# A change to a kernel

A Trainium2 kernel in raw Bass. Each change is traced through the code before it is run; then its result is given, and at the end why.

## The inputs

From the reference program:

~~~python
D_MODEL = 1024
BATCH = 1
SEQ = 512
DEPTH = 1
DEC_BATCH = 1
DEC_SEQ = 512
PAST_LEN = 128
GRID_W = 64
ROPE_THETA = 10000.0
Q_BLOCK = 128
RMS_EPS = 1e-6
GQA_HEADS = 8
GQA_KV_HEADS = 2
GQA_HEAD_DIM = 64
MLA_HEADS = 8
MLA_Q_LORA = 256
MLA_KV_LORA = 128
MLA_NOPE = 64
MLA_ROPE = 32
MLA_V = 64
D_GQA_OUT = GQA_HEADS * GQA_HEAD_DIM
D_MLA_OUT = MLA_HEADS * MLA_V
D_MIX = D_GQA_OUT + D_MLA_OUT
IN_SPLITS = (
    GQA_HEADS * GQA_HEAD_DIM,
    GQA_KV_HEADS * GQA_HEAD_DIM,
    GQA_KV_HEADS * GQA_HEAD_DIM,
    MLA_Q_LORA,
    MLA_KV_LORA,
    MLA_ROPE,
)
D_IN = sum(IN_SPLITS)
N_EXPERTS = 16
CAPACITY_FACTOR = 2
D_FF_EXPERT = 1024
kernel_name = "hybrid_gqa_mla_ec_moe_encoder"
_drawn_inputs = setup_inputs
def setup_inputs(seed: int = 0) -> dict:
    key = jax.random.key(seed)
    ks = jax.random.split(key, 24)
    f32 = jnp.float32
    def nrm(k, shape, fan_in):
        return jax.random.normal(k, shape, f32) * (fan_in ** -0.5)
    def gain(k, n):
        return 1.0 + 0.02 * jax.random.normal(k, (n,), f32)
    return {
        'x_prompt': jax.random.normal(ks[0], (BATCH, SEQ, D_MODEL), f32),
        'x_sample': jax.random.normal(ks[1], (DEC_BATCH, DEC_SEQ, D_MODEL), f32),
        'norm_attn': gain(ks[2], D_MODEL),
        'w_in': nrm(ks[3], (D_MODEL, D_IN), D_MODEL),
        'gqa_q_norm': gain(ks[4], GQA_HEAD_DIM),
        'gqa_k_norm': gain(ks[5], GQA_HEAD_DIM),
        'mla_q_a_norm': gain(ks[6], MLA_Q_LORA),
        'mla_w_uq': nrm(ks[7], (MLA_Q_LORA, MLA_HEADS * (MLA_NOPE + MLA_ROPE)), MLA_Q_LORA),
        'mla_q_nope_norm': gain(ks[8], MLA_NOPE),
        'mla_q_pe_norm': gain(ks[9], MLA_ROPE),
        'mla_kv_a_norm': gain(ks[10], MLA_KV_LORA),
        'mla_w_ukv': nrm(ks[11], (MLA_KV_LORA, MLA_HEADS * (MLA_NOPE + MLA_V)), MLA_KV_LORA),
        'mla_k_nope_norm': gain(ks[12], MLA_NOPE),
        'mla_k_pe_norm': gain(ks[13], MLA_ROPE),
        'out_norm_a': gain(ks[14], D_GQA_OUT),
        'out_norm_b': gain(ks[15], D_MLA_OUT),
        'w_o': nrm(ks[16], (D_MIX, D_MODEL), D_MIX),
        'norm_ffn': gain(ks[17], D_MODEL),
        'w_router': nrm(ks[18], (D_MODEL, N_EXPERTS), D_MODEL),
        'w_gate': nrm(ks[19], (N_EXPERTS, D_MODEL, D_FF_EXPERT), D_MODEL),
        'w_up': nrm(ks[20], (N_EXPERTS, D_MODEL, D_FF_EXPERT), D_MODEL),
        'w_down': nrm(ks[21], (N_EXPERTS, D_FF_EXPERT, D_MODEL), D_FF_EXPERT),
    }
def setup_inputs(seed=0):
    import zlib
    import numpy as np
    out = dict(_drawn_inputs(seed))
    spreads = {}
    factors = {'gqa_q_norm': 4.338,
     'gqa_k_norm': 3.893,
     'mla_q_a_norm': 3.763,
     'mla_q_nope_norm': 4.543,
     'mla_q_pe_norm': 6.606,
     'mla_k_nope_norm': 4.623,
     'mla_k_pe_norm': 7.026,
     'out_norm_a': 4.165,
     'out_norm_b': 4.308,
     'norm_ffn': 4.272}
    for name, (base, spread) in spreads.items():
        noise = np.random.default_rng([zlib.crc32(name.encode()), seed]).standard_normal(out[name].shape)
        drawn = base * np.exp(spread * noise) if base else spread * noise
        out[name] = __import__('jax').numpy.asarray(drawn.astype(out[name].dtype))
    for name, factor in factors.items():
        out[name] = (out[name] * factor).astype(out[name].dtype)
    return out
~~~

## The kernel

This version passes the check below. Parts that the changes do not touch are left out, as marked.

~~~python
from contextlib import ExitStack
import numpy as np
import concourse.bass as bass
from concourse import mybir
F32 = mybir.dt.float32
F32R = mybir.dt.float32r
U32 = mybir.dt.uint32
ALU = mybir.AluOpType
ACT = mybir.ActivationFunctionType
AX = mybir.AxisListType
P = 128
BANK = 512
EPS = 1e-6
SETS, SEQ, D = 2, 512, 1024
GRID_W, ROPE_THETA = 64, 10000.0
TS = SEQ // P
T = SETS * TS
KD = D // P
QH, KVH, HD = 8, 2, 64
MH, Q_LORA, KV_LORA, NOPE, PE_D, VD = 8, 256, 128, 64, 32, 64
QK = NOPE + PE_D
# ... lines 22 to 26 left out
D_IN = C_KPE + PE_D
UQ = MH * QK
UKV = MH * (NOPE + VD)
K_NOPE = MH * NOPE
KV_ROW = K_NOPE + PE_D + MH * VD
HEADS = QH + MH
GROUP = QH // KVH
EXPERTS, FF = 16, 1024
CAP = 2 * SEQ // EXPERTS
# ... lines 36 to 41 left out
SQUARE, QUARTERS = 32, 4
# ... lines 43 to 62 left out
class Phase:
# ... lines 64 to 67 left out
    def sem(self, name):
        self.sems.append(self.nc.alloc_semaphore(f"{name}_{self.suffix}"))
        return self.sems[-1]
# ... lines 71 to 74 left out
class Steps:
    def __init__(self, engine, sem):
        self.engine, self.sem, self.n = engine, sem, 0
# ... lines 78 to 80 left out
    def wait(self):
        self.engine.wait_ge(self.sem, self.n)
def build(nc, a, out):
    x_dram = a["x"].rearrange("(t p) d -> t p d", p=P)
    out_rows = out.rearrange("(t p) d -> t p d", p=P)
    o_dram = nc.dram_tensor("attention_out", [T, P, KD, P], F32).ap()
    r_dram = nc.dram_tensor("reciprocal_sums", [SETS * HEADS // 2, 2, P, TS], F32).ap()
# ... lines 88 to 94 stand in the diff
        ps = ctx.enter_context(nc.psum_tensor("ps", [P, 8, BANK], F32))
        def banks(first, n):
            return ps[:, first:first + n, :].rearrange("p b c -> p (b c)")
        k = {}
# ... lines 99 to 106 left out
        assert nc.sbuf_base >= tables_at + CHUNK * 4
        k["gcol"] = sb("gcol", [P, G_ROWS])
        k["gattn"] = sb("gattn", [P, KD])
        k["invn"] = sb("invn", [P, STATS + 2 * MH])
        k["minus_half"] = sb("minus_half", [P, 16])
        k["row_part"] = sb("row_part", [P, SETS])
        k["gates"] = sb("gates", [PAIRED, 2, CAP])
        k["idx8"] = sb("idx8", [PAIRED, 2, CAP], U32)
        shared_at = (nc.sbuf_base + 63) // 64 * 64
        arena = shared_at + T * P * 4
        class Map:
            def __init__(self, at):
                self.at = at
            def __call__(self, name, shape, dt=F32):
                free = int(np.prod(shape[1:])) * 4
                t = nc.alloc_sbuf_tensor_at(name, shape, dt, offset=self.at)
                self.at += (free + 63) // 64 * 64
                return t
# ... lines 125 to 130 left out
        rows = Map(arena)
        pj = rows("pj", [P, TS, D_IN])
        q_rows = rows("q_rows", [P, TS, MH, QK])
        kv_rows = rows("kv_rows", [P, TS, KV_ROW])
# ... lines 135 to 160 left out
        wm = Map(weights_at)
# ... lines 162 to 172 left out
        end = nc.sbuf_usable_end // 64 * 64
        hl = Map(hi_lo_at)
        temps["xhi"] = [hl("xhi0", [P, KD, P], F32R), wm("xhi1", [P, KD, P], F32R)]
        temps["xlo"] = [hl("xlo0", [P, KD, P], F32R), wm("xlo1", [P, KD, P], F32R)]
        temps["xb"], temps["xT"] = wm("xb", [P, KD, QUARTERS, SQUARE]), wm("xT", [P, KD, P])
        assert wm.at <= end and tm.at <= weights_at
# ... lines 179 to 185 stand in the diff
        att["rows"] = [first_rows, (pj, q_rows, kv_rows)]
        att["hi"] = [[am(f"{n}hi{i}", [P, SEQ], F32R) for i in range(2)] for n in "qk"]
        att["lo"] = [[am(f"{n}lo{i}", [P, SEQ], F32R) for i in range(2)] for n in "qk"]
        assert am.at <= sq_at
        am = Map(sq_at)
        att["hi"][1].append(am("khi2", [P, SEQ], F32R))
        att["lo"][1].append(am("klo2", [P, SEQ], F32R))
        assert am.at <= gains_at
        am = Map(gains_at)
        att["nmax"] = am("nmax", [P, SETS * HEADS * TS])
        att["sum"] = am("psum", [P, SETS * HEADS * TS])
# ... lines 197 to 202 stand in the diff
        assert bm.at <= w_in_end, (bm.at, w_in_end)
        om = Map(weights_at)
        wo = {}
        wo["hi"] = om("wohi", [P, KD, D], F32R)
        wo["raw"] = Map(om.at)("woraw", [P, 4, D])
        om2 = Map(om.at)
        om = Map(w_in_end)
        wo["lo"] = om("wolo", [P, KD, D], F32R)
        wo["small"] = om("smallo", [P, 128])
        wo["wr"] = om("wr", [P, KD, EXPERTS])
        wo["aff"] = [om(f"aff{i}", [P, 64]) for i in range(2)]
# ... lines 214 to 219 stand in the diff
        wo["othi"], wo["otlo"] = [om2("othi0", [P, KD, P], F32R)], [om2("otlo0", [P, KD, P], F32R)]
        wo["sq"] = om2("sqo", [P, D])
        wo["othi"].append(om2("othi1", [P, KD, P], F32R))
        wo["otlo"].append(om2("otlo1", [P, KD, P], F32R))
        wo["x1"] = [om2(f"x1_{i}", [P, D]) for i in range(2)]
        wo["h2T"] = om2("h2T", [P, KD, P])
        assert om2.at <= w_in_end
# ... lines 227 to 230 left out
        assert om3.at <= sq_at
# ... lines 232 to 235 left out
        assert om3.at <= weights_at, (om3.at - weights_at)
        mm = Map(arena)
# ... lines 238 to 253 left out
        mm.at = w_in_end
# ... lines 255 to 264 left out
        wo_loaded = ctx.enter_context(nc.semaphore("wo_loaded"))
# ... lines 266 to 268 left out
def project(phase, a, x_dram, k, tp, w, att, pj, q_rows, kv_rows, w_raw, uq_raw, ukv_raw, ps, banks, pj_dram, q_dram, kv_dram):
# ... lines 270 to 284 left out
    sem = phase.sem
# ... lines 286 to 288 left out
    w_loaded, u_loaded = [sem(f"w_loaded{i}") for i in range(KD)], sem("u_loaded")
# ... lines 290 to 295 left out
        sem(n) for n in ("lat_done", "proj_done", "row_copied", "row_squared"))
# ... lines 297 to 302 left out
    pj_stored, mla_stored = [sem(f"pj_stored{i}") for i in range(TS)], [sem(f"mla_stored{i}") for i in range(TS)]
    pj_back, mla_back = sem("pj_back"), sem("mla_back")
# ... lines 305 to 307 left out
    def sync_program(sp):
        def load_x(t):
            sp.dma_start(x[t % 2][:], x_dram[t]).then_inc(x_loaded[t % 2], 16)
        def load_blocks(t):
            rows = x_dram[t].rearrange("(q s) (c a r) -> a s c q r", s=SQUARE, a=P // SQUARE, r=SQUARE)
            for a in range(P // SQUARE):
                sp.dma_start(xb[a * SQUARE:(a + 1) * SQUARE], rows[a]).then_inc(xb_loaded, 16)
        load_x(0)
        for i in range(KD):
            if i == KD // 2:
                load_x(1)
            sp.dma_start(w_raw[:, i, :], a["w_in"][i * P:(i + 1) * P, :]).then_inc(w_loaded[i], 16)
        sp.dma_start(uq_raw[:], a["mla_w_uq"].rearrange("(k p) n -> p k n", p=P)).then_inc(u_loaded, 16)
        first = NOPE + VD
        sp.dma_start(ukv_raw[:, 0:UKV - first], a["mla_w_ukv"][:, first:UKV]).then_inc(u_loaded, 16)
        sp.dma_start(ukv_raw[:, UKV - first:UKV], a["mla_w_ukv"][:, 0:first]).then_inc(u_loaded, 16)
        for t in range(2, T):
# ... lines 325 to 331 left out
            load_x(t)
            u = t - TS
            if u >= 0:
# ... lines 335 to 343 stand in the diff
        sp.dma_start(pjB[:, :, 0:C_CQ], pj_dram).then_inc(pj_back, 16)
# ... lines 345 to 351 stand in the diff
            return col.unsqueeze(2).to_broadcast([P, n, m])
        def rotate(rows_ap, heads, rot, tab_ap, tmp):
            v = rows_ap.rearrange("p h (a b q) -> p h a b q", a=2, b=2)
            tv = tmp.rearrange("p (h a b q) -> p h a b q", h=heads, a=2, b=2)
            sin = tab_ap[:, 1, :].rearrange("p (a b q) -> p a b q", a=2, b=2)
            for b in range(2):
                for i in range(2):
                    steps.did(engine.tensor_tensor(tv[:, :, i, b, :], v[:, :, i, 1 - b, :],
                                                sin[:, i, b, :].unsqueeze(1).to_broadcast([P, heads, rot // 4]), ALU.mult))
            steps.wait()
            steps.did(engine.tensor_tensor(rows_ap, rows_ap, tab_ap[:, 0, :].unsqueeze(1).to_broadcast([P, heads, rot]), ALU.mult))
            steps.wait()
            return engine.tensor_tensor(rows_ap, rows_ap, tmp.rearrange("p (h c) -> p h c", h=heads), ALU.add)
        def row_norms(t):
            qk = pj[:, t % TS, 0:C_V].rearrange("p (h c) -> p h c", h=heads)
            engine.wait_ge(ra_done, t + 1)
            steps.did(engine.tensor_tensor(qk, qk, broadcast(rsa, heads, HD), ALU.mult))
            steps.wait()
        def rotate_keys_pe(t):
            kpe = pj[:, t % TS, C_KPE:D_IN].rearrange("p (h c) -> p h c", h=1)
            engine.wait_ge(c_normed, 3 * t + 3)
# ... lines 373 to 377 left out
        def rotate_keys(t):
# ... lines 379 to 381 left out
            engine.wait_ge(rows_ready, t + 1)
        def mla_parts(u):
            i = u % TS
            kn, q = kv_rows[:, i, 0:K_NOPE].rearrange("p (h c) -> p h c", h=MH), q_rows[:, i]
            def shared_keys():
                engine.wait_ge(kv_done, 3 * u + 3)
                steps.did(engine.tensor_copy(kv_rows[:, i, K_NOPE:K_NOPE + PE_D], pj[:, i, C_KPE:D_IN]))
            def keys():
                engine.wait_ge(rk_done, u + 1)
                steps.did(engine.tensor_tensor(kn, kn, broadcast(rsk, MH, NOPE), ALU.mult))
            def queries():
                engine.wait_ge(rb_done, u + 1)
                steps.did(engine.tensor_tensor(q[:, :, 0:NOPE], q[:, :, 0:NOPE], broadcast(rsb[:, 0:MH], MH, NOPE), ALU.mult))
            def queries_pe():
                steps.did(engine.tensor_tensor(q[:, :, NOPE:QK], q[:, :, NOPE:QK], broadcast(rsb[:, MH:2 * MH], MH, PE_D), ALU.mult))
                steps.wait()
                rotate(q[:, :, NOPE:QK], MH, PE_D, k["gqp"][:, i], ra[:, 0:MH * PE_D]).then_inc(mla_ready, 1)
                engine.wait_ge(mla_ready, u + 1)
            return shared_keys, keys, queries, queries_pe
        return row_norms, rotate_keys_pe, rotate_queries, rotate_keys, mla_parts
    def gpsimd_program(pool):
# ... lines 403 to 411 left out
        for b in range(QUARTERS):
            for n in range(SETS):
                pool.wait_ge(rows_set, 1 + SETS * b + n)
                pool.memset(k["row_part"][b * SQUARE:(b + 1) * SQUARE, n:n + 1], float(b + QUARTERS * n * SEQ)).then_inc(rows_set, 1)
        pool.wait_ge(rows_set, 1 + SETS * QUARTERS)
        pool.dma_start(k["invn"][:], a["invn"]).then_inc(const_loaded, 16)
        pool.wait_ge(w_loaded[KD - 2], 16)
        pool.dma_start(k["tab"][:], a["tab"].rearrange("(i p) c -> p i c", p=P)).then_inc(tables_loaded, 16)
        at = 0
# ... lines 421 to 424 left out
        def inverse_root(dst, src, scale, done):
            steps.did(pool.tensor_scalar(src, src, scale, EPS, ALU.mult, ALU.add))
            steps.wait()
            pool.tensor_tensor(dst, src, k["minus_half"][:, 0:src.shape[1]], ALU.pow).then_inc(done, 1)
# ... lines 429 to 554 left out
        for _ in range(9):
# ... lines 556 to 587 left out
    def scalar_program(act):
# ... lines 589 to 598 left out
        def split_weights():
            act.wait_ge(first_ready, 1)
            for i in range(KD):
                act.wait_ge(w_loaded[i], 16)
# ... lines 603 to 632 left out
        def latent_rows(t):
# ... lines 634 to 640 left out
            act.activation(pj[:, t % TS, C_CQ:D_IN], lat_ps, ACT.Copy, scale=rx[:, t:t + 1]).then_inc(lat_copied, 1)
# ... lines 642 to 659 left out
        def queries(u):
            act.wait_ge(uq_done, u + 1)
            if u >= TS:
                act.wait_ge(mla_stored[u - TS], 32)
# ... lines 664 to 670 left out
        def rows(t):
# ... lines 672 to 674 left out
            act.activation(pj[:, t % TS, 0:C_CQ], row_ps, ACT.Copy, scale=rx[:, t:t + 1]).then_inc(row_copied, 1)
# ... lines 676 to 678 left out
            act.activation(sq[:, 0:C_V], pj[:, t % TS, 0:C_V], ACT.Square).then_inc(row_squared, 1)
        def keys_values(u):
# ... lines 681 to 685 left out
            if u < LAST:
                act.activation(sqk[:].rearrange("p (h c) -> p h c", h=MH), nope, ACT.Square).then_inc(kv_done, 1)
            act.activation(kv_rows[:, u % TS, 0:K_NOPE].rearrange("p (h c) -> p h c", h=MH), nope, ACT.Copy).then_inc(kv_done, 1)
            act.activation(kv_rows[:, u % TS, K_NOPE + PE_D:KV_ROW].rearrange("p (h c) -> p h c", h=MH), value, ACT.Copy).then_inc(kv_done, 1)
# ... lines 690 to 726 left out
    def vector_program(dve):
# ... lines 728 to 766 left out
        def turn_blocks(t):
            dve.wait_ge(xb_loaded, 16 * (P // SQUARE) * (t - TURNED + 1))
# ... lines 769 to 788 left out
        def query_stats(u):
# ... lines 790 to 792 left out
            dve.tensor_reduce(ssb[:, MH:2 * MH], squares[:, :, NOPE:QK], AX.X, ALU.add).then_inc(stat_b, 1)
        def key_stats(u):
            dve.wait_ge(kv_done, 3 * u + 3 if u == LAST else 3 * u + 1)
            dve.tensor_reduce(ssk, sqk[:].rearrange("p (h c) -> p h c", h=MH), AX.X, ALU.add).then_inc(stat_k, 1)
# ... lines 797 to 809 left out
        for t in range(1, T):
# ... lines 811 to 836 left out
            elif t > 2:
# ... lines 838 to 840 left out
            if t == LAST:
                return row_stats, query_stats, key_stats, rb_done, rk_done
            mla_norms(t - 1)
            row_stats(t)
# ... lines 845 to 851 stand in the diff
    STEPS = 6
    ALL, HEAD_PAIRS = SETS * HEADS, SETS * HEADS // 2
    units = [(g, i) for g in range(ALL) for i in range(TS)]
    NU = len(units)
    qhi, khi = att["hi"]
    qlo, klo = att["lo"]
    paired = lambda kind, g: kind == "k" and g % HEADS >= QH + 2
    bare = lambda kind, g: kind == "k" and g % HEADS > QH
    second = lambda kind, g: g % 2 == 1 and (paired(kind, g) or kind == "q" and g % HEADS < QH)
    preps = []
    for g in range(ALL):
        h = g % HEADS
        if (h >= QH or h % GROUP == 0) and not second("k", g):
            preps.append(("k", g))
        if paired("k", g) and not second("k", g):
# ... lines 867 to 873 stand in the diff
        buffer_of[g] = h // GROUP if h < QH else 0 if h % 2 == 0 else 2 - (h - QH) // 2 % 2
        if ("k", g) in prep_index and buffer_of[g] in last_head:
            freed[g] = TS * (last_head[buffer_of[g]] + 1)
        last_head[buffer_of[g]] = g
    due = {}
    for kind, g in preps:
        late = kind == "q" and ("k", g) in prep_index and not second("k", g)
        due.setdefault(max(0, TS * (g - 1 - second("k", g) * (kind == "k")) + late) if g else -1, []).append((kind, g))
    PREP, S_BANKS, T_BANKS, OT_BANK, R_BANK = 0, (1, 2, 3), (4, 5), 6, 7
    pt, ot = att["pt"], att["ot"]
    sem = phase.sem
    prep_ready, prep_hi, prep_lo = sem("prep_ready"), sem("prep_hi"), sem("prep_lo")
    score_ready, max_done, exp_done = sem("score_ready"), sem("max_done"), sem("exp_done")
    pt_ready, pt_copied, pv_done = sem("pt_ready"), [sem("pt_copied_even"), sem("pt_copied_odd")], sem("pv_done")
    ot_copied, o_added = sem("ot_copied"), sem("o_added")
    o_shifted, o_scaled, rsum_done, pe_copied = (sem(n) for n in ("o_shifted", "o_scaled", "rsum_done", "pe_copied"))
    pj_stored, rk_done = project_signals["pj_stored"], project_signals["rk_done"]
# ... lines 891 to 896 stand in the diff
        return (h - QH - 1) % MH
    def value_of(g):
        pj, _, kv_rows = rows_of(g)
        h = g % HEADS
        if h < QH:
            c = C_V + h // GROUP * HD
            return pj[:, :, c:c + HD]
        c = K_NOPE + PE_D + place(h) * VD
        return kv_rows[:, :, c:c + VD]
    def wait_for_rows(engine, g):
# ... lines 907 to 913 stand in the diff
            engine.wait_ge(mla_ready, T)
    def turned_place(u):
        return pt[u // TS % 2][:, :, u % TS * P:(u % TS + 1) * P]
    def sync_program(sp, route_first, route_second, route_rest):
        def spread_reciprocals(n):
            sp.wait_ge(rsum_done, n + 1)
            sp.dma_start(r_dram[n].rearrange("e p i -> p e i"),
                         att["sum"][:, 2 * TS * n:2 * TS * (n + 1)].rearrange("p (e i) -> p e i", e=2)).then_inc(r_stored, 16)
            sp.wait_ge(r_stored, STORED + 16 * (n + 1))
            if n == 1:
                sp.wait_ge(mla_ready, T)
            elif n >= 2:
                sp.wait_ge(o_scaled, n - 1)
# ... lines 927 to 932 stand in the diff
            sp.dma_start(o_dram[TS * s:TS * (s + 1), :, c, :].rearrange("i p t -> p i t"),
                         att["heads"][n % OUT_RING]).then_inc(o_stored[n % OUT_RING], 16)
        def load_output_weights(i):
            if i >= 2:
                sp.wait_ge(wo_lo, 2 * (i - 1))
            if i == 3:
# ... lines 939 to 950 stand in the diff
                store_heads(n - 1)
            if n == HEADS // 2 + 2:
                load_output_weights(3)
            elif n == HEAD_PAIRS - 3:
                route_first(sp, n)
            elif n == HEAD_PAIRS - 2:
# ... lines 957 to 959 left out
    def gpsimd_program(pool, row_roots, last_squares, query_roots, key_roots, row_norms, rotate_keys_pe, rotate_queries, rotate_keys, mla_parts, group_sums, acc_done):
        LAST = T - 1
        def add_halves(g):
            n = g // 2
            rows, other = (slice(0, VD), slice(VD, P)) if g % 2 == 0 else (slice(VD, P), slice(0, VD))
            both, head = att["ot"][g % 2][:].rearrange("d (i t) -> d i t", i=TS), att["heads"][n % OUT_RING][rows]
# ... lines 966 to 970 left out
            pool.tensor_tensor(head, head, both[rows], ALU.add).then_inc(o_added, 1)
            pool.wait_ge(o_added, g + 1)
        def scale_heads(n):
            heads = att["heads"][n % OUT_RING]
            pool.wait_ge(r_loaded[n % 2], MLA_STORED + 32 * (n // 2 + 1))
            pool.tensor_tensor(heads, heads, att["r"][n % 2][:].rearrange("d (t i) -> d i t", i=TS), ALU.mult).then_inc(o_scaled, 1)
# ... lines 977 to 1007 left out
        def copy_rotary_keys(g):
            to, unused, count = copies[g]
            pool.wait_ge(prep_lo, prep_index["k", g // HEADS * HEADS + QH] + 1)
            if unused:
                pool.wait_ge(score_ready, unused)
            for m, part in enumerate((khi, klo)):
                pool.tensor_copy(part[to][NOPE:QK, :], part[0][NOPE:QK, :].bitcast(F32)).then_inc(pe_copied, 1)
# ... lines 1015 to 1017 left out
        for g in range(GROUP, ALL):
# ... lines 1019 to 1026 left out
        add_halves(ALL - 2)
        scale_heads(HEAD_PAIRS - 2)
        group_sums(0)
        pool.wait_ge(acc_done, 1)
        add_halves(ALL - 1)
# ... lines 1032 to 1041 stand in the diff
            if n:
                pe.wait_ge(prep_lo, n)
            for i in range(TS):
                if h < QH and kind == "q":
                    src, dst = pj[:, i, h * HD:(h + 2) * HD], ps[:, PREP, i * P:(i + 1) * P]
# ... lines 1047 to 1057 stand in the diff
            g, i = units[u]
            if i == 0:
                pe.wait_ge(prep_lo, prep_index["q", g] + 1)
            if u >= 3:
                pe.wait_ge(exp_done, u - 2)
            elif u:
                pe.wait_ge(row_copied, T)
            if i == 0 and g % HEADS in (QH + 1, QH + 3):
                pe.wait_ge(pe_copied, 4 * (g // HEADS) + (2 if g % HEADS == QH + 1 else 4))
            dst, q, kk, cols = ps[:, S_BANKS[u % 3], :], g % 2, buffer_of[g], slice(i * P, (i + 1) * P)
            if g % HEADS < QH:
                pe.matmul(dst, qhi[q][:, cols], khi[kk][:], start=True, stop=False)
                last = pe.matmul(dst, qhi[q][:, cols], klo[kk][:], start=False, stop=True)
            else:
                pe.matmul(dst, qhi[q][0:QK, cols], khi[kk][0:QK, :], start=True, stop=False)
                pe.matmul(dst, qhi[q][0:QK, cols], klo[kk][0:QK, :], start=False, stop=False)
                last = pe.matmul(dst, qlo[q][0:QK, cols], khi[kk][0:QK, :], start=False, stop=True)
# ... lines 1075 to 1099 left out
        for u in range(NU + STEPS):
            if u == 2:
                keys_values(T - 1)
            for kind, g in due.get(u, []):
                prepare(kind, g)
            if u < NU:
                scores(u)
            finished = u // TS - 2 if u >= 2 * TS and u % TS == 0 and u // TS - 2 < ALL else None
# ... lines 1108 to 1116 left out
            elif u == NU + 4:
                product(0, 2)
                product(0, 3)
        route_rest()
    def scalar_program(act, rows, queries, keys_values, o_high, o_squares, route_rest):
# ... lines 1122 to 1128 stand in the diff
                    act.wait_ge(score_ready, TS * (g - 1))
            else:
# ... lines 1131 to 1137 stand in the diff
            elif h < QH:
                act.activation(dst[0:HD, :], src[0:HD, :], ACT.Copy)
                act.activation(dst[HD:P, :], src[0:HD, :], ACT.Copy).then_inc(prep_hi, 1)
            elif bare(kind, g):
                part, gain = (slice(NOPE, P), G_KN2) if second(kind, g) else (slice(0, NOPE), G_KN)
                act.activation(dst[0:NOPE, :], src[part, :], ACT.Copy, scale=k["gcol"][part, gain:gain + 1]).then_inc(prep_hi, 1)
            else:
                gain = G_QN if kind == "q" else G_KN
                act.activation(dst[0:QK, :], src[0:QK, :], ACT.Copy, scale=k["gcol"][0:QK, gain:gain + 1]).then_inc(prep_hi, 1)
        scale_at = {HEADS + 3: 0, HEADS + 4: 1, HEADS + 5: 2, HEADS + 6: 3, HEADS + QH: 4, HEADS + QH + 1: 5,
                    HEADS + QH + 3: 6, HEADS + QH + 4: 7}
        def scale_output_weights(i):
            raw = wo["raw"][:, i % 4, :]
            act.wait_ge(wo_loaded, 16 * (2 if i < 4 else i // 2 + 1))
# ... lines 1152 to 1155 left out
        rows(T - 1)
        queries(T - 1)
        for u in range(NU + STEPS):
            for kind, g in due.get(u, []):
                prepare(kind, g)
            if 1 <= u <= NU:
# ... lines 1162 to 1165 left out
                act.activation(att["p"][v % 3][:], ps[:, S_BANKS[v % 3], :], ACT.Exp, bias=att["nmax"][:, v:v + 1],
                               accum_out=att["sum"][:, v:v + 1]).then_inc(exp_done, 1)
# ... lines 1168 to 1186 left out
            elif u == NU + 1:
                o_high(0, 1)
            elif u == NU + 3:
                o_squares(0)
        route_rest()
    def vector_program(dve, row_stats, query_stats, key_stats, rb_done, rk_done, o_low, route_rest):
        def prepare(kind, g):
# ... lines 1194 to 1200 stand in the diff
                dve.scalar_tensor_tensor(out=dst[low, :], in0=src[high, :], scalar=float(HD) ** -0.5,
                                         in1=dst[high, :].bitcast(F32), op0=ALU.mult, op1=ALU.subtract).then_inc(prep_lo, 1)
            elif h < QH:
                kk = buffer_of[g]
                for part in (slice(0, HD), slice(HD, P)):
                    last = dve.tensor_tensor(klo[kk][part, :], src[0:HD, :], khi[kk][part, :].bitcast(F32), ALU.subtract)
                last.then_inc(prep_lo, 1)
            elif bare(kind, g):
                part, gain = (slice(NOPE, P), G_KN2) if second(kind, g) else (slice(0, NOPE), G_KN)
                hi, lo = khi[buffer_of[g]], klo[buffer_of[g]]
                dve.scalar_tensor_tensor(out=lo[0:NOPE, :], in0=src[part, :], scalar=k["gcol"][part, gain:gain + 1],
                                         in1=hi[0:NOPE, :].bitcast(F32), op0=ALU.mult, op1=ALU.subtract).then_inc(prep_lo, 1)
            else:
                hi, lo = (qhi[g % 2], qlo[g % 2]) if kind == "q" else (khi[buffer_of[g]], klo[buffer_of[g]])
# ... lines 1215 to 1220 stand in the diff
        for u in range(NU + STEPS):
            if u < NU:
                dve.wait_ge(score_ready, u + 1)
                dve.tensor_reduce(att["nmax"][:, u:u + 1], ps[:, S_BANKS[u % 3], :], AX.X, ALU.max,
                                  negate=True).then_inc(max_done, 1)
            if 0 <= u - 3 < NU and (u - 3) % 2 == 0:
                v = u - 3
                dve.wait_ge(pt_ready, v + 1)
                if v >= 2 * TS:
                    dve.wait_ge(pv_done, v // TS - 1)
                dve.tensor_copy(turned_place(v),
# ... lines 1232 to 1237 stand in the diff
                dve.wait_ge(exp_done, 2 * TS * (n + 1))
                dve.reciprocal(sums, sums).then_inc(rsum_done, 1)
            if u == 5:
                row_stats(LAST)
            elif u == 6:
                dve.wait_ge(rb_done, LAST)
                query_stats(LAST)
            elif u == 10:
# ... lines 1246 to 1249 left out
            elif u == NU + 2:
                o_low(0, 1)
        route_rest()
    attend_signals = {"exp_done": exp_done, "pt_copied": pt_copied, "ot_copied": ot_copied,
                      "score_ready": score_ready, "prep_lo": prep_lo, "pt_ready": pt_ready, "wo_lo": wo_lo, "preps": len(preps),
                      "ones_ready": ones_ready, "o_stored": o_stored, "mla_stored": project_signals["mla_stored"],
                      "w_loaded": project_signals["w_loaded"]}
    return (sync_program, gpsimd_program, tensor_program, scalar_program, vector_program), attend_signals
def load_chunk(sp, a, moe, raw_loaded, slot, name, e, i):
    dst = moe["raw"][slot][:].rearrange("p (k n) -> p k n", k=2)
    if isinstance(e, int) and e == 0 and name in GATE_UP:
        rows = a[name][0].rearrange("(b j k l) n -> l b j k n", b=QUARTERS, j=SQUARE, k=2)
        for part in range(P // SQUARE):
            sp.dma_start(dst[part * SQUARE:(part + 1) * SQUARE], rows[part, i]).then_inc(raw_loaded[slot], 16)
        return
    if name in GATE_UP:
        src = a[name][bass.ds(e, 1)].rearrange("e (p c) n -> p (e c) n", c=KD)[:, 2 * i:2 * i + 2, :]
    else:
        src = a[name][bass.ds(e, 1), 2 * i * P:2 * (i + 1) * P, :].rearrange("e (p k) n -> p (e k) n", k=2)
    sp.dma_start(dst, src).then_inc(raw_loaded[slot], 16)
def route(phase, a, x_dram, k, wo, moe, ps, banks, o_dram, r_dram, out_rows, h2_rows, raw_loaded, attend_signals):
    exp_done, pt_copied, ot_copied, score_ready, prep_lo, pt_ready, wo_lo, preps, ones_ready = (
        attend_signals[n] for n in ("exp_done", "pt_copied", "ot_copied", "score_ready", "prep_lo", "pt_ready", "wo_lo", "preps", "ones_ready"))
# ... lines 1273 to 1277 left out
    UNITS, ALL = SETS * HEADS * TS, SETS * HEADS
# ... lines 1279 to 1296 left out
    sem = phase.sem
    xr_loaded, W_LOADED = attend_signals["w_loaded"][0:3], 16
# ... lines 1299 to 1308 left out
    def load_rows(sp, j):
# ... lines 1310 to 1313 left out
        sp.dma_start(o[j % 2][:], o_dram[t]).then_inc(o_loaded[j % 2], 16)
# ... lines 1315 to 1333 left out
    def sync_program(sp):
# ... lines 1335 to 1337 left out
        wait_for_stores(sp, ALL // 2)
# ... lines 1339 to 1353 left out
    def gpsimd_pieces(pool):
        steps = Steps(pool, psteps)
        def inverse_root(dst, src, n, done):
            steps.did(pool.tensor_scalar(src, src, 1.0 / n, EPS, ALU.mult, ALU.add))
            steps.wait()
            pool.tensor_tensor(dst, src, k["minus_half"][:, 0:src.shape[1]], ALU.pow).then_inc(done, 1)
# ... lines 1360 to 1370 left out
        def rest():
# ... lines 1372 to 1379 left out
            for a in range(GROUPS):
                rows = slice(32 * a, 32 * a + 32)
                pool.wait_ge(wr_scaled, 2 + a)
                pool.tensor_copy(picks[rows, :], k["ident"][rows, 32 * a:32 * a + EXPERTS]).then_inc(wr_scaled, 1)
            pool.wait_ge(wr_scaled, 2 + GROUPS)
            for j in range(1, T + 1):
# ... lines 1386 to 1400 left out
                rows = h2[u % 2][:].rearrange("p (b c j) -> p b c j", b=QUARTERS, j=SQUARE)
                pool.tensor_tensor(rows, rows, gffn[:].rearrange("p (b j c) -> p b c j", b=QUARTERS, j=SQUARE), ALU.mult).then_inc(h2_done, 1)
        return group_sums, acc_done, rest
    def tensor_pieces(pe):
        def group_squares(j):
            pe.wait_ge(acc_done, j + 1)
            if j == 0:
                pe.wait_ge(prep_lo, preps)
# ... lines 1409 to 1444 left out
        def x_transposes(j, b):
# ... lines 1446 to 1448 left out
            else:
                pe.wait_ge(ot_copied, ALL)
# ... lines 1451 to 1515 left out
    def scalar_pieces(act):
# ... lines 1517 to 1558 left out
        def scale_rows(j):
# ... lines 1560 to 1562 left out
            act.activation(h2[j % 2][:].rearrange("p (b c j) -> p b c j", b=QUARTERS, j=SQUARE),
                           x1[j % 2][:].rearrange("p (b j c) -> p b c j", b=QUARTERS, j=SQUARE), ACT.Copy, scale=r2(j)).then_inc(h2_scaled, 1)
# ... lines 1565 to 1586 left out
    def vector_pieces(dve):
# ... lines 1588 to 1596 left out
        def add_first(j):
            dve.wait_ge(wo_done, 2 * j + 1)
            dve.wait_ge(ro_done, j + 1)
            dve.wait_ge(xr_loaded[j % 3], W_LOADED + 16 * (j // 3 + 1))
# ... lines 1601 to 1648 left out
        def largest(part, tokens, r, rows=None):
            values, _ = list_of(part, r)
            steps.did(dve.max(values, k["affT"][:, tokens] if rows is None else rows))
        def find(part, tokens, r, rows=None):
# ... lines 1653 to 1656 left out
        def top_eight(part, tokens, r, rows=None):
            values, _ = list_of(part, r)
# ... lines 1659 to 1668 left out
        def merge():
            first, second = k["gates"][:, 0, :], k["gates"][:, 1, CAP - 1::-1]
# ... lines 1671 to 1729 left out
def experts(phase, a, k, moe, ps, banks, out, h2_dram, raw_loaded, route_signals):
# ... lines 1731 to 1757 left out
    sem = phase.sem
# ... lines 1759 to 1788 left out
    def gpsimd_program(pool):
        need_copied, need_free, need_output = (pool.alloc_register(n) for n in ("need_copied", "need_free", "need_output"))
        def gather(e):
            pool.wait_ge(idx_ready, SETS + QUARTERS)
            pool.tensor_copy(moe["take"][:].unsqueeze(2), idx4[:, :, bass.ds(e, 1)]).then_inc(psteps, 1)
            pool.reg_mov(need_copied, e)
            pool.wait_ge(idx_ready, SETS + QUARTERS)
# ... lines 1796 to 1831 left out
    def tensor_program(pe):
# ... lines 1833 to 1837 left out
        def gate_up(e, i):
            first = isinstance(e, int) and e == 0
# ... lines 1840 to 1923 left out
        for _ in range(24):
# ... lines 1925 to 1936 left out
        pe.wait_ge(idx_ready, SETS + QUARTERS)
# ... lines 1938 to 2017 left out
    def vector_program(dve):
# ... lines 2019 to 2060 left out
        for n in range(SETS):
            slots, columns = slice(n * CAP, (n + 1) * CAP), ps[0:CAP, Y[0], P + 32 * n:P + 32 * n + EXPERTS]
            dve.tensor_scalar(moe["idxT"][slots, :], columns, float(n * SEQ), None, ALU.add).then_inc(idx_ready, 1)
# ... lines 2064 to 2072 left out
        dve.wait_ge(rows_set, 1 + SETS * QUARTERS)
# ... lines 2074 to 2088 left out
        for j in range(1, GU_CHUNKS):
# ... lines 2090 to 2099 left out
            elif j == GU_CHUNKS - 5:
# ... lines 2101 to 2104 left out
        low(htlo, hthi, 1, hthi_done, 2 * LAST + 2, htlo_done)
    return sync_program, gpsimd_program, tensor_program, scalar_program, vector_program
def project_and_attend(nc, a, x_dram, k, temps, w, att, wo, pj, q_rows, kv_rows, w_raw, uq_raw, ukv_raw,
                       ps, banks, o_dram, r_dram, wo_loaded, pj_dram, q_dram, kv_dram, moe, out_rows, h2_rows, raw_loaded, out, h2_dram):
# ... lines 2109 to 2115 stand in the diff
        with nc.Block() as block:
            @block.sync
            def _(sp):
                project_programs[0](sp)
                attend_programs[0](sp, *route_sync)
                expert_programs[0](sp)
            @block.gpsimd
            def _(pool):
                group_sums, acc_done, route_rest = route_gpsimd(pool)
                attend_programs[1](pool, *project_programs[1](pool), group_sums, acc_done)
# ... lines 2126 to 2128 left out
            def _(pe):
                attend_programs[2](pe, *project_programs[2](pe), *route_tensor(pe))
                expert_programs[2](pe)
            @block.scalar
            def _(act):
                attend_programs[3](act, *project_programs[3](act), *route_scalar(act))
                expert_programs[3](act)
            @block.vector
            def _(dve):
# ... lines 2138 to 2158 left out
~~~

## The check

Each version is built for the chip and then run in the instruction-level simulator with its race detector on. The run must end, and the outputs must be finite and agree with the reference within bounds. A version can fail by a data race, a semaphore race, a deadlock, NaN or inf, wrong values, a read of memory that it has not written, or a refusal by the build. The simulator fills memory that was never written with NaN and refuses most reads of bytes that still belong to an earlier tile.

## Change 1, to the kernel above

~~~diff
--- before.py
+++ after.py
@@ -88,7 +88,7 @@
     h2_dram = nc.dram_tensor("h2", [T * P, D], F32).ap()
     h2_rows = h2_dram.rearrange("(t p) d -> t p d", p=P)
     pj_dram = nc.dram_tensor("first_pj", [P, TS, C_CQ], F32).ap()
-    q_dram = nc.dram_tensor("first_q", [P, TS, MH * QK], F32).ap()
+    q_dram = nc.dram_tensor("latent_q", [SETS, P, TS, MH * QK], F32).ap()
     kv_dram = nc.dram_tensor("first_kv", [P, TS, KV_ROW], F32).ap()
     with ExitStack() as ctx:
         sb = lambda name, shape, dt=F32: ctx.enter_context(nc.sbuf_tensor(name, shape, dt))
@@ -179,7 +179,8 @@
         bm = Map(weights_at)
         first_rows = (bm("pjB", [P, TS, HEADS * VD]),)
         assert bm.at <= latents_end
-        first_rows += (bm("q_rowsB", [P, TS, MH, QK]), bm("kv_rowsB", [P, TS, KV_ROW]))
+        bm.at += TS * MH * QK * 4
+        first_rows += (None, bm("kv_rowsB", [P, TS, KV_ROW]))
         bm.at = max(bm.at, weights_at + (KD + 4) * D * 4)
         am = Map(temps_at)
         att = {}
@@ -197,6 +198,9 @@
         assert am.at <= small_at
         att["p"] = [bm(f"prob{i}", [P, SEQ]) for i in range(3)]
         att["pt"] = [bm(f"probT{i}", [P, TS, SEQ]) for i in range(2)]
+        qm = Map(shared_at)
+        att["qb"] = [qm(f"q_blocks{i}", [P, TS, QUARTERS, SQUARE]) for i in range(2)]
+        assert qm.at <= arena
         att["ot"] = [bm(f"ot{i}", [P, SEQ]) for i in range(2)]
         att["heads"] = [pj[:, :, C_CQ + r * P:C_CQ + (r + 1) * P] for r in range(OUT_RING)]
         att["r"] = [Map(clo_at - 3 * P * 4)("r0", [P, SEQ]), Map(ra_at)("r1", [P, SEQ])]
@@ -214,6 +218,8 @@
         wo["wrwide"] = om("wrwide", [P, KD, 32])
         wo["parts"] = om("parts", [P, P])
         wo["picks"] = om("picks", [P, EXPERTS])
+        assert om.at <= end
+        att["qT"] = om("q_turned", [P, SEQ])
         assert om.at <= end
         om3 = Map(temps_at)
         wo["o"], wo["x"] = [om2("o0", [P, KD, P])], [om2("xr0", [P, D])]
@@ -335,9 +341,9 @@
                 sp.wait_ge(rows_ready, u + 1)
                 sp.dma_start(pj_dram[:, u, :], pj[:, u, 0:C_CQ]).then_inc(pj_stored[u], 16)
                 sp.wait_ge(mla_ready, u + 1)
-                sp.dma_start(q_dram[:, u, :], q_rows[:, u].rearrange("p h c -> p (h c)")).then_inc(mla_stored[u], 16)
+                sp.dma_start(q_dram[0, :, u, :], q_rows[:, u].rearrange("p h c -> p (h c)")).then_inc(mla_stored[u], 16)
                 sp.dma_start(kv_dram[:, u, :], kv_rows[:, u]).then_inc(mla_stored[u], 16)
-        pjB, qB, kvB = att["rows"][0]
+        pjB, _, kvB = att["rows"][0]
         for u in range(TS):
             sp.wait_ge(pj_stored[u], 16)
         sp.wait_ge(lat_done, T)
@@ -345,7 +351,6 @@
         for u in range(TS):
             sp.wait_ge(mla_stored[u], 32)
         sp.wait_ge(proj_done, T)
-        sp.dma_start(qB[:].rearrange("p t h c -> p t (h c)"), q_dram).then_inc(mla_back, 16)
         sp.dma_start(kvB[:], kv_dram).then_inc(mla_back, 16)
     def row_pieces(engine, steps):
         def broadcast(col, n, m):
@@ -845,7 +850,7 @@
     signals = {"rows_ready": rows_ready, "mla_ready": mla_ready, "kv_done": kv_done, "proj_done": proj_done,
                "row_copied": row_copied, "ones_ready": ones_ready, "rows_set": rows_set, "rk_done": rk_done, "pj_stored": pj_stored, "mla_stored": mla_stored, "pj_back": pj_back, "mla_back": mla_back, "xlo_done": xlo_done, "clo_done": clo_done, "w_loaded": w_loaded}
     return (sync_program, gpsimd_program, tensor_program, scalar_program, vector_program), signals
-def attend(phase, project_signals, a, k, att, wo, ps, banks, o_dram, r_dram, wo_loaded):
+def attend(phase, project_signals, a, k, att, wo, ps, banks, o_dram, r_dram, q_dram, wo_loaded):
     rows_ready, mla_ready, kv_done, proj_done, row_copied, pj_back, mla_back, xlo_done, clo_done, ones_ready = (
         project_signals[n] for n in ("rows_ready", "mla_ready", "kv_done", "proj_done", "row_copied", "pj_back", "mla_back",
                                      "xlo_done", "clo_done", "ones_ready"))
@@ -867,7 +872,9 @@
             preps.append(("k", g + 1))
         preps.append(("q", g))
     prep_index = {p: n for n, p in enumerate(preps)}
-    transposed = [sum(1 for p in preps[:n + 1] if not second(*p)) for n in range(len(preps))]
+    latent_query = lambda kind, g: kind == "q" and g % HEADS >= QH
+    transposed = [sum(1 for p in preps[:n + 1] if not second(*p) and not latent_query(*p)) for n in range(len(preps))]
+    latent_heads = [g for g in range(ALL) if latent_query("q", g)]
     buffer_of, last_head, freed = {}, {}, {}
     for g in range(ALL):
         h = g % HEADS
@@ -891,6 +898,9 @@
     o_stored, r_stored, STORED = pj_stored[:OUT_RING], pj_stored[OUT_RING], 16
     r_loaded, MLA_STORED = project_signals["mla_stored"][2:4], 32
     wo_hi, wo_lo, wo_scaled = sem("wo_hi"), sem("wo_lo"), sem("wo_scaled")
+    qb_loaded, q_stored, W_LOADED = project_signals["w_loaded"][3:5], project_signals["w_loaded"][5], 16
+    q_turned = sem("q_turned")
+    qb, qT = att["qb"], att["qT"]
     def rows_of(g):
         return att["rows"][g // HEADS]
     def place(h):
@@ -907,7 +917,7 @@
         if g == 0:
             engine.wait_ge(pj_back, 16)
         elif g == QH:
-            engine.wait_ge(mla_back, 32)
+            engine.wait_ge(mla_back, 16)
         elif g == HEADS:
             engine.wait_ge(rows_ready, T)
         elif g == HEADS + QH:
@@ -927,6 +937,19 @@
             for e in range(2):
                 sp.dma_start(att["r"][n % 2][e * VD:(e + 1) * VD, :],
                              r_dram[n, e].rearrange("p i -> (p i)").partition_broadcast(VD)).then_inc(r_loaded[n % 2], 16)
+        def store_queries():
+            for i in range(TS):
+                sp.dma_start(q_dram[1, :, i, :], att["rows"][1][1][:, i].rearrange("p h c -> p (h c)")).then_inc(q_stored, 16)
+        def load_queries(g):
+            m = latent_heads.index(g)
+            if m >= 2:
+                sp.wait_ge(q_turned, m - 1)
+            if m == MH:
+                sp.wait_ge(q_stored, W_LOADED + 16 * TS)
+            for a in range(QK // SQUARE):
+                c = (g % HEADS - QH) * QK + a * SQUARE
+                sp.dma_start(qb[m % 2][a * SQUARE:(a + 1) * SQUARE],
+                             q_dram[g // HEADS, :, :, c:c + SQUARE].rearrange("(b s) i r -> s i b r", s=SQUARE)).then_inc(qb_loaded[m % 2], 16)
         def store_heads(n):
             s, c = n // KD, n % KD
             sp.wait_ge(o_scaled, n + 1)
@@ -939,12 +962,20 @@
                 sp.wait_ge(wo_loaded, 16 * 3)
             sp.dma_start(wo["raw"][:, 2 * (i % 2):2 * (i % 2) + 2, :],
                          a["w_o"].rearrange("(k p) n -> p k n", p=P)[:, 2 * i:2 * i + 2, :]).then_inc(wo_loaded, 16)
+        load_queries(QH)
+        load_queries(QH + 1)
         for n in range(HEAD_PAIRS):
+            first = HEADS + QH if n == HEADS // 2 - 2 else 2 * n + 4
+            if first % HEADS > QH or n == HEADS // 2 - 2:
+                load_queries(first)
+                load_queries(first + 1)
             if n == HEADS // 2:
                 sp.wait_ge(o_added, HEADS)
                 load_output_weights(0)
                 load_output_weights(1)
             spread_reciprocals(n)
+            if n == 1:
+                store_queries()
             if n == HEADS // 2 + 1:
                 load_output_weights(2)
             if n:
@@ -1032,10 +1063,10 @@
         scale_heads(HEAD_PAIRS - 1)
     def tensor_program(pe, first_key, finish_tile, product, route_rest):
         def prepare(kind, g):
-            if second(kind, g):
+            if second(kind, g) or latent_query(kind, g):
                 return
             n = prep_index[kind, g]
-            pj, q_rows, kv_rows = rows_of(g)
+            pj, _, kv_rows = rows_of(g)
             h = g % HEADS
             if kind == "k":
                 wait_for_rows(pe, g)
@@ -1047,11 +1078,9 @@
                 elif h < QH:
                     c = C_K + h // GROUP * HD
                     src, dst = pj[:, i, c:c + HD], ps[0:HD, PREP, i * P:(i + 1) * P]
-                elif kind == "k":
+                else:
                     c, width = place(h) * NOPE, 2 * NOPE if paired(kind, g) else NOPE if h > QH else QK
                     src, dst = kv_rows[:, i, c:c + width], ps[0:width, PREP, i * P:(i + 1) * P]
-                else:
-                    src, dst = q_rows[:, i, h - QH, :], ps[0:QK, PREP, i * P:(i + 1) * P]
                 last = pe.transpose(dst, src, k["ident"][:])
             last.then_inc(prep_ready, 1)
         def scores(u):
@@ -1122,7 +1151,10 @@
         def prepare(kind, g):
             n = prep_index[kind, g]
             h = g % HEADS
-            act.wait_ge(prep_ready, transposed[n])
+            if latent_query(kind, g):
+                act.wait_ge(q_turned, latent_heads.index(g) + 1)
+            else:
+                act.wait_ge(prep_ready, transposed[n])
             if kind == "q":
                 dst = qhi[g % 2]
                 if g >= 2:
@@ -1131,7 +1163,7 @@
                 dst = khi[buffer_of[g]]
                 if g in freed:
                     act.wait_ge(score_ready, freed[g])
-            src = ps[:, PREP, :]
+            src = qT if latent_query(kind, g) else ps[:, PREP, :]
             if h < QH and kind == "q":
                 part = slice(HD, P) if second(kind, g) else slice(0, HD)
                 act.activation(dst[part, :], src[part, :], ACT.Copy, scale=float(HD) ** -0.5).then_inc(prep_hi, 1)
@@ -1194,7 +1226,7 @@
             n = prep_index[kind, g]
             h = g % HEADS
             dve.wait_ge(prep_hi, n + 1)
-            src = ps[:, PREP, :]
+            src = qT if latent_query(kind, g) else ps[:, PREP, :]
             if h < QH and kind == "q":
                 dst = qhi[g % 2]
                 high, low = (slice(HD, P), slice(0, HD)) if second(kind, g) else (slice(0, HD), slice(HD, P))
@@ -1215,6 +1247,11 @@
                 gain = G_QN if kind == "q" else G_KN
                 dve.scalar_tensor_tensor(out=lo[0:QK, :], in0=src[0:QK, :], scalar=k["gcol"][0:QK, gain:gain + 1],
                                          in1=hi[0:QK, :].bitcast(F32), op0=ALU.mult, op1=ALU.subtract).then_inc(prep_lo, 1)
+        def turn_queries(g):
+            m = latent_heads.index(g)
+            dve.wait_ge(qb_loaded[m % 2], W_LOADED + 16 * (QK // SQUARE) * (m // 2 + 1))
+            dve.transpose(qT[0:QK, :], qb[m % 2][0:QK].rearrange("p i b r -> p (i b r)")).then_inc(q_turned, 1)
+        turn_at = {u - 1: g for u, listed in due.items() for kind, g in listed if latent_query(kind, g)}
         LAST = T - 1
         prepare("k", 0)
         prepare("q", 0)
@@ -1232,6 +1269,8 @@
                                 ps[:, T_BANKS[0], :].rearrange("p (a c) -> p a c", a=TS)).then_inc(pt_copied[0], 1)
             for kind, g in due.get(u, []):
                 prepare(kind, g)
+            if u in turn_at:
+                turn_queries(turn_at[u])
             if u >= 10 and (u - 10) % (2 * TS) == 0:
                 n = (u - 10) // (2 * TS)
                 sums = att["sum"][:, 2 * TS * n:2 * TS * (n + 1)]
@@ -2109,7 +2148,7 @@
     with Phase(nc, "p") as phase:
         project_programs, signals = project(phase, a, x_dram, k, temps, w, att, pj, q_rows, kv_rows, w_raw, uq_raw, ukv_raw,
                                             ps, banks, pj_dram, q_dram, kv_dram)
-        attend_programs, attend_signals = attend(phase, signals, a, k, att, wo, ps, banks, o_dram, r_dram, wo_loaded)
+        attend_programs, attend_signals = attend(phase, signals, a, k, att, wo, ps, banks, o_dram, r_dram, q_dram, wo_loaded)
         (route_sync, route_gpsimd, route_tensor, route_scalar, route_vector), route_signals = route(
             phase, a, x_dram, k, wo, moe, ps, banks, o_dram, r_dram, out_rows, h2_rows, raw_loaded, attend_signals)
         expert_programs = experts(phase, a, k, moe, ps, banks, out, h2_dram, raw_loaded, {**route_signals, "rows_set": signals["rows_set"]})
~~~

### Trace

1. Hunks in order.
- `q_dram` becomes `[SETS, P, TS, MH*QK]`.
- `q_rowsB` becomes a gap of the same bytes, and slot 1 of `first_rows` is `None`.
- `att["qb"]` is two tiles from `shared_at`. `att["qT"]` follows `picks`, with an assert against `end`.
- The store of set 0 goes to `q_dram[0]`, and the `qB` reload is removed.
- `attend` takes `q_dram`. `transposed` skips latent queries, and `latent_heads` is new.
- `w_loaded[3:5]` serve as `qb_loaded` and `w_loaded[5]` as `q_stored`. `q_turned` is new.
- The `mla_back` wait drops from 32 to 16.
- Sync gains `store_queries` and `load_queries`. PE skips latent queries. ACT and DVE read `qT`, and DVE gains `turn_queries`.

2. Space. One `qb` tile is 4*4*32*4 = 2048 bytes, so two take 4096. `arena = shared_at + T*P*4` gives 8*128*4 = 4096. The assert `qm.at <= arena` holds exactly. The gap is 4*8*96*4 = 12288 bytes, already a multiple of 64, so `kv_rowsB` and everything after it keep their places. `qT` adds 2048 bytes. The sum to `end` cannot be formed from the printed lines.

3. Does the block layout give the old transpose? The load puts q[token 32b+s of tile i, column c+r] at `qb[32a+s, i, b, r]`. VectorE transposes only 32x32 blocks, as the Trainium skill's page on VectorE states. Each block (s, r) becomes (r, s), so `qT[32a+r, 128i+32b+s]` holds feature 32a+r of token 32b+s. The old PE result had feature on partitions and `i*P` + token on columns, so the values match. `c = (g % HEADS - QH) * QK + a*SQUARE` covers 96 features with a = 0..2, and the column order is that of `rearrange("p h c -> p (h c)")`.

4. Operand legality. The DMAs touch DRAM and SBUF, with partitions in dim 0 and a contiguous run of 32. The transpose is SBUF to SBUF, both operands starting at partition 0. In the latent `scalar_tensor_tensor`, `qT`, `gcol` and `hi` all start at partition 0, the same quadrant.

5. Which heads does sync load? Before the loop, 8 and 9. For n=0,1,2 `first` is 4, 6, 8, and none exceeds 8 modulo 16. n=3 loads 10 and 11, n=4 loads 12 and 13, n=5 loads 14 and 15, n=6 loads 24 and 25. n=7..10 give remainders 2, 4, 6, 8, hence nothing. n=11,12,13 load 26 to 31. n=14,15 give 0 and 2. All sixteen heads load once, in `latent_heads` order.

6. When are they turned? A latent q has due `TS*(g-1)+late`. Late is 1 for 8, 9, 10, 12, 14 and 0 for 11, 13, 15. The due units are 29, 33, 37, 40, 45, 48, 53, 56, and the turns come at 28, 32, 36, 39, 44, 47, 52, 55. In set 1 the turns are at 92, 96, 100, 103, 108, 111, 116, 119. No key of `turn_at` collides.

7. Ring reuse of `qb`. Load m waits `q_turned >= m-1`, which means indices 0..m-2 are turned, and m-2 was the previous user. The wait for m is 16 + 48*(m//2+1): 64 for m=0, 112 for m=2, 400 for m=15. Only one load per semaphore is in flight, because m+2 cannot be issued before m is turned. The three DMAs of one load share a semaphore, but the wait asks for their full total.

8. Can the borrowed semaphores meet an old wait? `w_loaded[i]` receives 16 once in `project`. ACT's `act.wait_ge(w_loaded[i], 16)` in `split_weights` precedes every `proj_done` increment. Sync issues the first query load only after `sp.wait_ge(proj_done, T)`. Route takes `[0:3]` and pool takes `KD - 2` = 6, disjoint from 3, 4, 5.

9. DRAM ordering. For `q_dram[0]`, sync waits `mla_stored[u] >= 32` for all four tiles before any load. For `q_dram[1]`, `store_queries` follows `spread_reciprocals(1)`, which holds `sp.wait_ge(mla_ready, T)`. Four stores bring `q_stored` to 16+64 = 80, exactly the wait at m == MH = 8. Both tests `m >= 2` and `m == MH` run for that load.

10. Does sync deadlock? At n=3 it waits for turns 1 and 2 (u=28, 32), while `spread_reciprocals(3)` already needs DVE at u=34. At n=4 the turns are at 36 and 39, against a reciprocal at 42. At n=5 they are 44 and 47, against 50. At n=6 they are 52 and 55, against 58. At n=13 they are 108 and 111, against 114. In the other direction, the turn at 36 needs iteration 3, reached after the reciprocal at 26. The turn at 52 needs n=5, after the reciprocal at 42 and `store_heads(3)`, whose heads 6 and 7 finish on PE at u=32 and 36. The turn at 116 needs n=13, after the reciprocal at 106 and `store_heads(11)`, whose heads 22 and 23 finish at 96 and 100. The pool loop order is left out, but two heads of lag still fit. No cycle appears.

11. Reuse of `qT`. Can the turn for g+1 overtake a reader? ACT reads for g before `prep_hi`, and DVE's prepare for g waits `dve.wait_ge(prep_hi, n + 1)`. That prepare precedes the next turn: q10 at 37, turn 11 at 39. DVE's own read is earlier in its queue; the VectorE queue is strict FIFO by the skill's TensorE page, and other DVE instructions stand between. The later read comes after the turn's completion through `q_turned`, ACT's wait and `prep_hi`.

12. PREP bank and counts. PE still waits `prep_lo >= n` before each transpose, which covers skipped entries. `transposed[n]` omits the same entries that PE returns from. For k10, k11, q10 the second key keeps its partner's count. `qhi` is guarded by `score_ready >= TS*(g-1)`, and `qlo` follows through `prep_hi`. `scores` keeps its own `prep_lo` wait.

13. Removed waits. `mla_back` now has one DMA, so 16 is complete. The K path still waits for it at g=8. `mla_stored` still gets 32 per tile, so `MLA_STORED = 32` remains true. `value_of` ignores slot 1, and no printed reader of the `None` is left.

14. Who else owns the new bytes? The tenants of `shared_at` are left out. Its 4096 bytes match a T*P row; whether `affT`, a name used in the router's selection, lies there is not shown. `qT` lies where the projection's late buffers may lie. Its first write is at u=28, after the last tile. Expert buffers from `w_in_end` are also left out.

15. Weighing. Data layout, counts, ring reuse, DRAM order and the sync schedule all close. The riskiest new access is the early load into `qb` at `shared_at`. It is ordered after the projection matmuls by `sp.wait_ge(proj_done, T)`, while the region's other users stay unseen. The riskiest printed reuse is `qT`, closed by `dve.wait_ge(prep_hi, n + 1)`. A pass is the forecast, with a data race on an unseen tenant as the residual risk.

Verdict before the run: it passes the check (chance of passing: 77 in 100).

### Result

The version failed with a data race.

~~~text
RaceCondition: Single-core race (core 0)
WRITE(q_turned_121) without proper synchronization with prior op READ(q_turned_121) which is DVE instruction #376, but this WRITE is only synchronized with DVE instructions through #375.
Prior Instruction I-7584 : DVE TensorScalarPtr wait:S[prep_hi_p]>=17 out=[dt.float32r@qlo0_92_set:[[512, 96], [1, 512]]] in=[dt.float32@q_turned_121_set:[[512, 96], [1, 512]], dt.float32@gcol_set+19:[[30, 96], [1, 1]], dt.float32@qhi0_88_set:[[512, 96], [1, 512]]] op0=AluOpType.mult reverse0=False op1=AluOpType.subtract reverse1=False apply_transpose=False is_tensor_scalar_addr=False is_scalar_tensor_tensor=True is_tensor_tensor_scan=False negate_second_output=False  update:S[prep_lo_p]++1
Current Instruction I-7593 : DVE StreamTranspose wait:S[w_loaded4_p]>=112 out=[dt.float32@q_turned_121_set:[[512, 96], [1, 512]]] in=[dt.float32@q_blocks1_106_set:[[512, 96], [1, 512]]]  update:S[q_turned_p]++1
~~~

## Why change 1 failed

Another version passed the same check. Against the failing version:

~~~diff
--- before.py
+++ after.py
@@ -1250,6 +1250,8 @@
         def turn_queries(g):
             m = latent_heads.index(g)
             dve.wait_ge(qb_loaded[m % 2], W_LOADED + 16 * (QK // SQUARE) * (m // 2 + 1))
+            if m:
+                dve.wait_ge(prep_lo, prep_index["q", latent_heads[m - 1]] + 1)
             dve.transpose(qT[0:QK, :], qb[m % 2][0:QK].rearrange("p i b r -> p (i b r)")).then_inc(q_turned, 1)
         turn_at = {u - 1: g for u, listed in due.items() for kind, g in listed if latent_query(kind, g)}
         LAST = T - 1
~~~

The rule, as the message applies it: a write needs a semaphore path from the earlier read or an explicit drain after it, even when both are VectorE instructions.

`prep_hi_p>=17` is the wait of `prepare("q", 10)`. Counting `preps`, its index is 16, and it reads `qT` at u=37. `w_loaded4_p>=112` is the wait of `turn_queries(11)` at u=39: m=3, 16 + 48*2.

For this read, VectorE's printed route back to its own `prep_lo` is through PE. `scores` waits `prep_lo` only at `i == 0`, so head 10's comes at unit 40. At u=39 VectorE has waited only for `score_ready >= 40`, which covers units 0 to 39. The read, #376, is therefore uncovered.

Turns at 32 and 36 escape because unit 32 or 36 has been awaited by then. By the same count the turns of heads 13 and 15 (u=47, 55) and 27, 29 and 31 (103, 111, 119) are exposed; not run.

The added `dve.wait_ge(prep_lo, prep_index["q", latent_heads[m - 1]] + 1)` asks for exactly 17 here and supplies the missing edge.

A chip is likely unharmed. The Trainium skill's VectorE page measured that one intervening VectorE op removes even a stale read-after-write, and the reductions of u=38 and u=39 stand between. It gives no measurement for a write after a read.

On a chip. Only the checker objects to this; by the code and the pages no harm to the result on a chip follows (not run).

The trace in hindsight. Step 11 picked the failing pair, "q10 at 37, turn 11 at 39", then closed it with "the VectorE queue is strict FIFO" and intervening instructions. That is issue order, with no semaphore shown. `dve.wait_ge(prep_hi, n + 1)` orders ScalarE's read of `qT` and precedes VectorE's own read, so it cannot cover that read. Step 15 named the same line as the closure of the `qT` reuse, which repeats the error.

The printed code would have shown it: `if i == 0: pe.wait_ge(prep_lo, prep_index["q", g] + 1)` set against `dve.wait_ge(score_ready, u + 1)` makes unit 40 the first proof, one unit after the turn. Step 6 already held the pattern: due units 37, 45 and 53 are followed by turns at 39, 47 and 55, each just before units 40, 48 and 56.

The layout, ring, count and schedule arithmetic of steps 3, 5 to 7, 9 and 10 recounts correctly.

To carry over. When a change gives one engine both the last read and the next write of a single-buffered tile, find the semaphore or the explicit drain by which that engine has observed its own read. If the path runs through another engine, check every iteration where the write is scheduled earlier than usual.
